# A change to a kernel

A Trainium2 kernel in Tile. Each change is traced through the code before it is run; then its result is given, and at the end why.

## The inputs

From the reference program:

~~~python
D_MODEL = 1024
BATCH = 1
SEQ = 512
DEPTH = 2
DEC_BATCH = 8
DEC_SEQ = 1
PAST_LEN = 4096
PAGE_SIZE = 128
N_MIXERS = 2
N_CHUNK_LAYERS = (DEPTH + N_MIXERS - 1) // N_MIXERS
N_DELTA_LAYERS = DEPTH // N_MIXERS
CHUNK = 128
D_A = 2 * D_MODEL
H_A = 8
HD_A = D_A // H_A
H_B = 8
DK = 128
DV = 128
KEY_DIM = H_B * DK
VAL_DIM = H_B * DV
QKV_DIM = 2 * KEY_DIM + VAL_DIM
B_IN_DIM = QKV_DIM + VAL_DIM + 2 * H_B
CONV_W = 4
DELTA_CHUNK = 64
D_FF = ((8 * D_MODEL + 3 * 256 - 1) // (3 * 256)) * 256
EPS = 1e-6
kernel_name = "hybrid_chunkmlp_gdn_decode_step"
_drawn_inputs = setup_inputs
def setup_inputs(seed: int = 0) -> dict:
    key = jax.random.key(seed)
    ks = jax.random.split(key, 24)
    f32 = jnp.float32
    NA, NB = N_CHUNK_LAYERS, N_DELTA_LAYERS
    def nrm(k, shape, scale):
        return jax.random.normal(k, shape, f32) * scale
    def gain(k, shape):
        return 1.0 + 0.05 * jax.random.normal(k, shape, f32)
    dt = jnp.exp(jax.random.uniform(ks[16], (NB, H_B), f32, math.log(1e-3), math.log(1e-1)))
    return {
        'x_prompt': nrm(ks[0], (BATCH, SEQ, D_MODEL), 1.0),
        'x_sample': nrm(ks[1], (DEC_BATCH, DEC_SEQ, D_MODEL), 1.0),
        'state_delta': nrm(ks[2], (NB, DEC_BATCH, H_B, DK, DV), 0.1),
        'state_conv': nrm(ks[3], (NB, DEC_BATCH, CONV_W - 1, QKV_DIM), 1.0),
        'norm_mix': gain(ks[4], (DEPTH, D_MODEL)),
        'norm_ffn': gain(ks[5], (DEPTH, D_MODEL)),
        'norm_final': gain(ks[6], (D_MODEL,)),
        'a_w_in': nrm(ks[7], (NA, D_MODEL, 2 * D_A), D_MODEL ** -0.5),
        'a_v_norm': gain(ks[8], (NA, D_A)),
        'a_w_spatial': nrm(ks[9], (NA, H_A, CHUNK, CHUNK), 0.5 * CHUNK ** -0.5),
        'a_b_spatial': 1.0 + 0.1 * jax.random.normal(ks[10], (NA, H_A, CHUNK), f32),
        'a_w_out': nrm(ks[11], (NA, D_A, D_MODEL), 0.5 * D_A ** -0.5),
        'b_w_in': nrm(ks[12], (NB, D_MODEL, B_IN_DIM), D_MODEL ** -0.5),
        'b_w_conv': nrm(ks[13], (NB, CONV_W, QKV_DIM), CONV_W ** -0.5),
        'b_a_log': jnp.log(jax.random.uniform(ks[14], (NB, H_B), f32, 1.0, 16.0)),
        'b_dt_bias': dt + jnp.log(-jnp.expm1(-dt)),
        'b_o_norm': gain(ks[15], (NB, DV)),
        'b_w_out': nrm(ks[17], (NB, VAL_DIM, D_MODEL), 0.5 * VAL_DIM ** -0.5),
        'ffn_w_in': nrm(ks[18], (DEPTH, D_MODEL, 2 * D_FF), D_MODEL ** -0.5),
        'ffn_w_out': nrm(ks[19], (DEPTH, D_FF, D_MODEL), 0.5 * D_FF ** -0.5),
    }
def setup_inputs(seed=0):
    import zlib
    import numpy as np
    out = dict(_drawn_inputs(seed))
    spreads = {}
    factors = {'b_o_norm': 3.707}
    for name, (base, spread) in spreads.items():
        noise = np.random.default_rng([zlib.crc32(name.encode()), seed]).standard_normal(out[name].shape)
        drawn = base * np.exp(spread * noise) if base else spread * noise
        out[name] = __import__('jax').numpy.asarray(drawn.astype(out[name].dtype))
    for name, factor in factors.items():
        out[name] = (out[name] * factor).astype(out[name].dtype)
    return out
~~~

## The kernel

This version passes the check below. Parts that the changes do not touch are left out, as marked.

~~~python
from contextlib import ExitStack
import concourse.bass as bass
import concourse.tile as tile
from concourse import mybir
from concourse.masks import make_identity
from concourse._compat import with_exitstack
F32 = mybir.dt.float32
F32R = mybir.dt.float32r
I32 = mybir.dt.int32
AF = mybir.ActivationFunctionType
ALU = mybir.AluOpType
PSUM = bass.MemoryType.PSUM
P = 128
D = 1024
KD = D // P
DA = 2048
DFF = 2816
NF = DFF // P
H = 8
C = 128
NCH = 4
T = 512
NS = 8
TT = T + NS
QKV = 3072
GATE0 = 3072
BA0 = 4096
EPS = 1e-6
EARLY = 2
BIG = 1e30
HALF = ((0, 256), (256, 264))
PARTS = (((0, P), (P, P)), ((0, P), (P, P), (2 * P, NS)))
# ... lines 33 to 40 left out
):
    nc = tc.nc
    cst = ctx.enter_context(tc.tile_pool(name="cst", bufs=1))
    big = ctx.enter_context(tc.tile_pool(name="big", bufs=1))
    wraw = ctx.enter_context(tc.tile_pool(name="wraw", bufs=4))
    wspl = ctx.enter_context(tc.tile_pool(name="wspl", bufs=4))
    t1p = ctx.enter_context(tc.tile_pool(name="t1p", bufs=6))
    t2p = ctx.enter_context(tc.tile_pool(name="t2p", bufs=6))
    sm = ctx.enter_context(tc.tile_pool(name="sm", bufs=2))
    sc = ctx.enter_context(tc.tile_pool(name="sc", bufs=3))
    mmp = ctx.enter_context(tc.tile_pool(name="mmp", bufs=3, space=PSUM))
    axp = ctx.enter_context(tc.tile_pool(name="axp", bufs=3, space=PSUM))
    sxp = ctx.enter_context(tc.tile_pool(name="sxp", bufs=2, space=PSUM))
    uid = [0]
    def nm(s):
        uid[0] += 1
        return f"{s}{uid[0]}"
    def region(i, shape, name, dt=F32):
        return big.tile(shape, dt, tag=f"R{i}", name=nm(name))
    def regions(i, name, dt=F32):
        return big.tile([P, 2, 8 * TT], dt, tag=f"D{i}", name=nm(name))
    def part(t, i, n):
        return t[:, i, :n * P].rearrange("p (a b) -> p a b", a=n)
    def t1(shape=(P, 264)):
        return t1p.tile(list(shape), F32, tag="t1", name=nm("t1_"))
    def t2(shape=(P, 528)):
        return t2p.tile(list(shape), F32, tag="t2", name=nm("t2_"))
    def small(shape, name):
        return sm.tile(list(shape), F32, tag=name, name=nm(name))
    def mmps():
        return mmp.tile([P, 512], F32, tag="mm", name=nm("mm"))
    def axps():
        return axp.tile([P, 512], F32, tag="ax", name=nm("ax"))
    def sxps():
        return sxp.tile([P, 512], F32, tag="sx", name=nm("sx"))
    def sc2():
        return sc.tile([P, 4, P], F32, tag="sc2", name=nm("sc2_"))
    V, S, G, PE = nc.vector, nc.scalar, nc.gpsimd, nc.tensor
    ones = cst.tile([P, P], F32, name="ones")
    G.memset(ones, 1.0)
    mhalf = cst.tile([P, 1], F32, name="mhalf")
    G.memset(mhalf, -0.5)
    warm = cst.tile([P, 1], F32, name="warm")
    S.activation(warm, ones[:, 0:1], AF.Gelu_apprx_tanh)
    ident = cst.tile([P, P], F32, name="ident")
    make_identity(nc, ident)
    def const_load(ap, shape, name):
        t = cst.tile(list(shape), F32, name=name)
        nc.sync.dma_start(t, ap)
        return t
    def rsqrt(s, n, p=P):
        if n <= 4:
            y = sm.tile([P, 4], F32, tag="rs_p", name=nm("rs_p"), bufs=4)[:p, :n]
            G.tensor_tensor(y, s, mhalf[:p].to_broadcast((p, n)), ALU.pow)
            return y
        if n <= 32:
            y = sm.tile([P, 32], F32, tag="rs_y", name=nm("rs_y"), bufs=4)[:p, :n]
            u = sm.tile([P, 32], F32, tag="rs_u", name=nm("rs_u"))[:p, :n]
        else:
            y, u = t1()[:p, :n], t1()[:p, :n]
        yi = y.bitcast(I32)
        V.tensor_scalar(yi, s.bitcast(I32), 1, None, ALU.logical_shift_right)
        V.tensor_scalar(yi, yi, -1, 0x5F1FFFF9, ALU.mult, ALU.add)
        V.scalar_tensor_tensor(u, y, -0.375 * 0.703952253, y, ALU.mult, ALU.mult)
        V.tensor_tensor(u, u, s, ALU.mult)
        V.scalar_tensor_tensor(y, u, 0.375 * 0.703952253 * 2.38924456, y, ALU.add, ALU.mult)
        V.scalar_tensor_tensor(u, y, 64.0 / 9.0, y, ALU.mult, ALU.mult)
        V.tensor_tensor(u, u, s, ALU.mult)
        V.scalar_tensor_tensor(u, u, -10.0 / 3.0, u, ALU.add, ALU.mult)
        V.scalar_tensor_tensor(y, u, 5.0, y, ALU.add, ALU.mult)
        return y
    def load_raw(src, nk, parts=1):
        raw = wraw.tile([P, 8, P], F32, tag="raw", name=nm("raw"))
        n = nk // parts
        for i in range(0, nk, n):
            nc.sync.dma_start(raw[:, i:i + n, :], src[:, i:i + n, :])
        return raw
    def split_w(raw, nk, eng=None, parts=1):
        w = wspl.tile([P, 2, 8, P], F32R, tag="wsp", name=nm("wsp"))
        n = nk // parts
        for i in range(0, nk, n):
            r, hi = raw[:, i:i + n, :], w[:, 0, i:i + n, :]
            S.copy(hi, r)
            (eng or V).tensor_tensor(w[:, 1, i:i + n, :], r, hi.bitcast(F32), ALU.subtract)
        return w
    def weights(src, nk=KD, eng=None):
        return split_w(load_raw(src, nk), nk, eng)
    steps = {}
    done = [0]
    wide = [True]
    def after(n, step):
        steps.setdefault(done[0] + n, []).append(step)
    def mm3(w, nk, act, h, add=True):
        ps = products(w, nk, act, h, add)
        done[0] += 1
        for step in steps.pop(done[0], ()):
            step()
        return ps
    def pin(ins):
        tc.keep_in_program_order(ins)
    def products(w, nk, act, h, add):
        c0, n = HALF[h]
        ps = mmps()
# ... lines 144 to 156 left out
        return ps
    def split_act(tmp, act, k, c0, n, eng=None):
        hi = act[:, 0, k, c0:c0 + n]
        S.copy(hi, tmp)
        (eng or G).tensor_tensor(act[:, 1, k, c0:c0 + n], tmp, hi.bitcast(F32), ALU.subtract)
    class Norm:
        def __init__(self):
            self.acc = sm.tile([P, TT], F32, tag="sqacc", name=nm("sqacc"), bufs=1)
            self.r = None
            self.rest = {}
        def add(self, x, k, h, eng=None, split=False):
            c0, n = HALF[h]
            a = self.acc[:, c0:c0 + n]
            if k == 0:
                S.activation(a, x[:, k, c0:c0 + n], AF.Square)
            else:
                t = t1()[:, :n]
                S.activation(t, x[:, k, c0:c0 + n], AF.Square)
                if split and k == KD - 1:
                    self.rest[h] = t
                    return
                (eng or V).tensor_tensor(a, a, t, ALU.add)
# ... lines 179 to 192 left out
        def finish(self, h, at=1):
            c0, n = HALF[h]
            dg = []
            def reduce():
                r = self.factors(h)
                for i, (o, w) in enumerate(PARTS[h]):
                    dg.append(t1()[:w, :w])
                    V.tensor_scalar(dg[i], ident[:w, :w], r[:w, i:i + 1], None, ALU.mult)
            def spread():
                rb = axps()
                for i, (o, w) in enumerate(PARTS[h]):
                    pin(
                        PE.matmul(rb[:, o:o + w], lhsT=ones[:w, :], rhs=dg[i], start=True, stop=True))
                if self.r is None:
                    self.r = sm.tile([P, TT], F32, tag="rbc", name=nm("rbc"), bufs=1)
                S.copy(self.r[:, c0:c0 + n], rb[:, :n])
            after(at, reduce)
            after(at + 1, spread)
        def scaled(self, ps, h):
            c0, n = HALF[h]
            t = t1()[:, :n]
            V.tensor_tensor(t, ps[:, :n], self.r[:, c0:c0 + n], ALU.mult)
            return t
    class Feed:
        def __init__(self, x, gain, region, name, after=None):
            self.x, self.gain, self.region, self.name, self.after = x, gain, region, name, after
            self.act = self.norm = None
        def __call__(self, k, h, eng=None):
            self.split(k, h)
            self.square(k, h, eng)
        def split(self, k, h):
            if self.act is None:
                self.act = act_pair(self.region, self.name)
                self.norm = Norm()
            c0, n = HALF[h]
            xs = self.x[:, k, c0:c0 + n]
            hi = self.act[:, 0, k, c0:c0 + n]
            gk = self.gain[:, k:k + 1]
            S.activation(hi, xs, AF.Copy, scale=gk)
            V.scalar_tensor_tensor(self.act[:, 1, k, c0:c0 + n], xs, gk, hi.bitcast(F32), ALU.mult, ALU.subtract)
            if self.after:
                self.after(k, h)
        def square(self, k, h, eng=None, at=1):
            self.norm.add(self.x, k, h, V if k >= 6 else eng)
            if k == KD - 1:
                self.norm.finish(h, at)
    def act_pair(i, name):
        return regions(i, name, F32R).rearrange("p a (k t) -> p a k t", k=8)
    def out_proj(w_out, k0, nk, act, x, xin=None, then=None, early=((), ()), halves=(0, 1), tail=2):
        ws, first = dict(early[0]), dict(early[1])
        order = [(j, h) for h in range(2) for j in ws] + [(n, h) for n in range(len(ws), 8 - tail) for h in range(2)]
        for j, h in order + [(j, h) for h in halves for j in range(8 - tail, 8)]:
            if j not in ws:
                ws[j] = weights(w_out[j][:, k0:k0 + nk, :], nk)
            c0, w = HALF[h]
            ps = mm3(ws[j], nk, act, h, False) if h or j not in first else first[j]
            dst = x[:, j, c0:c0 + w]
            V.tensor_tensor(dst, ps[:, :w], (xin(j)[:, c0:c0 + w] if xin else dst), ALU.add)
            if wide[0] and not h:
                V.tensor_tensor(dst, ps[:, w:], dst, ALU.add)
            if then:
                then(j, h)
    ps = mmps()
    for i in range(14):
        PE.matmul(ps[:, :P], lhsT=ones, rhs=ones, start=True, stop=True)
    x = region(0, [P, KD, TT], "x")
    gmix = const_load(g_mix, (P, 2, KD), "gmix")
    raw0 = []
    for h in range(2):
        c0, n = HALF[h]
        for q in range(0, KD, 2):
            nc.sync.dma_start(x[:, q:q + 2, c0:c0 + n], x_in[:, q:q + 2, c0:c0 + n])
            if (h, q) in ((0, 0), (0, 6)):
                raw0.append(load_raw(a_w_in[16 + len(raw0)], KD, 2 if q == 0 else 1))
    gv = const_load(a_gv, (P, 16), "gv")
    w00 = const_load(a_w00.partition_broadcast(P), (P, 16), "w00")
# ... lines 269 to 271 left out
    feed = Feed(x, gmix[:, 0], 1, "hn")
    w0 = []
    for h in range(2):
        for k in range(KD):
            if k in (1, 7) and not h:
                w0.append(split_w(raw0[len(w0)], KD, V, 2 if k == 1 else 1))
            feed.split(k, h)
    hn, norm = feed.act, feed.norm
    misc = region(7, [P, 4160], "misc")
    wsT = misc[:, 0:1024].rearrange("p (g t) -> p g t", g=8)
    bb = misc[:, 1024:2048].rearrange("p (g t) -> p g t", g=8)
    wsm = misc[:, 2048:3072].rearrange("p (g t) -> p g t", g=8)
    nc.sync.dma_start(wsm, a_wsT)
    nc.sync.dma_start(bb, a_b.partition_broadcast(P))
    G.affine_select(wsT, wsm, [[0, 8], [1, C]], ALU.is_ge, 0.0, base=0, channel_multiplier=-1)
    vtm56 = regions(5, "vtm")
    vtm = [vtm56[:, i, :2 * DA].rearrange("p (c d) -> p c d", c=2) for i in range(2)]
    vs = misc[:, 3072:3200].rearrange("p (n b) -> p n b", n=16)
    ssv = small([P, 8, NCH], "ssv")
    def transposed(u, vf):
        for j in range(2):
            G.tensor_copy(vs[:, 2 * u + j, :], vf[j][:, T:TT])
        for c in range(NCH):
            ps = axps()
            for j in range(2):
                PE.transpose(ps[:, j * P:(j + 1) * P], vf[j][:, c * C:(c + 1) * C], ident)
            dst = vtm[c // 2][:, c % 2, u * 256:(u + 1) * 256]
            V.tensor_copy(dst, ps[:, :256])
            S.activation(t1()[:, :256], ps[:, :256], AF.Square, accum_out=ssv[:, u, c:c + 1])
    for u in range(8):
        ws = [weights(a_w_in[16 + 2 * u + j], eng=V) if u else w0[j] for j in range(2)]
        vf = [t2(), t2()]
        order = ((0, 0), (1, 0), (0, 1), (1, 1))
        for j, h in order:
            c0, nn = HALF[h]
            ps = mm3(ws[j], KD, hn, h)
            if u > 1:
                S.activation(vf[j][:, c0:c0 + nn], norm.scaled(ps, h), AF.Gelu_apprx_tanh)
            else:
                V.tensor_copy(vf[j][:, c0:c0 + nn], ps[:, :nn])
        if not u:
            for h in range(2):
                for k in range(KD):
                    feed.square(k, h, V, 1 + 2 * h)
            vf0 = vf
            continue
        if u == 1:
            for v in (vf0, vf):
                for j, h in order:
                    c0, nn = HALF[h]
                    f = v[j][:, c0:c0 + nn]
                    V.tensor_tensor(f, f, norm.r[:, c0:c0 + nn], ALU.mult)
                    S.activation(f, f, AF.Gelu_apprx_tanh)
            transposed(0, vf0)
        transposed(u, vf)
    sv = small([P, NCH], "sv")
    V.tensor_reduce(sv, ssv.rearrange("p u c -> p c u"), mybir.AxisListType.X, ALU.add)
    V.tensor_scalar(sv, sv, 1.0 / DA, EPS, ALU.mult, ALU.add)
    rv = rsqrt(sv, NCH)
    for c in range(NCH):
        v_c = vtm[c // 2][:, c % 2, :]
        if c % 2:
            S.activation(v_c, v_c, AF.Copy, scale=rv[:, c:c + 1])
        else:
            V.tensor_scalar(v_c, v_c, rv[:, c:c + 1], None, ALU.mult)
    sq16 = t1()[:, :128].rearrange("p (n b) -> p n b", n=16)
    G.tensor_tensor(sq16, vs, vs, ALU.mult)
    svs = small([P, NS], "svs")
    V.tensor_reduce(svs, sq16.rearrange("p n b -> p b n"), mybir.AxisListType.X, ALU.add)
    ps = axps()
    PE.matmul(ps[:, :NS], lhsT=ones, rhs=svs, start=True, stop=True)
    V.tensor_scalar(svs, ps[:, :NS], 1.0 / DA, EPS, ALU.mult, ALU.add)
    rvs = rsqrt(svs, NS)
    G.tensor_tensor(vs, vs, rvs[:, None, :].to_broadcast((P, 16, NS)), ALU.mult)
    G.tensor_tensor(vs, vs, gv[:, :, None].to_broadcast((P, 16, NS)), ALU.mult)
    nc.sync.dma_start(chunk_v, vs)
    mixs = misc[:, 3200:3328].rearrange("p (n b) -> p n b", n=16)
    G.tensor_tensor(mixs, vs, w00[:, :, None].to_broadcast((P, 16, NS)), ALU.mult)
    G.tensor_tensor(mixs, mixs, b00[:, :, None].to_broadcast((P, 16, NS)), ALU.add)
    feed = Feed(x, gffn[:, 0], 1, "hf")
    for half in range(2):
        mid = act_pair(3, "mid")
        ws = {}
        for k, h in [(k, h) for k in range(6) for h in range(2)] + [(6, 0), (7, 0), (6, 1), (7, 1)]:
            if True:
                if k not in ws:
                    ws[k] = weights(a_w_in[half * 8 + k])
                n = half * 8 + k
                c0, nn = HALF[h]
                ps = mm3(ws[k], KD, hn, h)
                ug = norm.scaled(ps, h)
                S.activation(ug, ug, AF.Gelu_apprx_tanh)
                px = axps()
                for i in range(2):
                    PE.matmul(px[:, i * C:(i + 1) * C], lhsT=vtm[h][:, i, n * P:(n + 1) * P], rhs=wsT[:, n // 2, :], start=True, stop=True)
                m = t1()
                V.scalar_tensor_tensor(
                    m[:, :256].rearrange("p (c t) -> p c t", c=2), px[:, :256].rearrange("p (c t) -> p c t", c=2),
                    gv[:, n:n + 1], bb[:, n // 2, None, :].to_broadcast((P, 2, C)), ALU.mult, ALU.add)
                if h:
                    G.tensor_copy(m[:, 256:264], mixs[:, n, :])
                V.tensor_tensor(m[:, :nn], m[:, :nn], ug, ALU.mult)
                split_act(m[:, :nn], mid, k, c0, nn)
        out_proj(a_w_out, half * 8, 8, mid, x, then=feed if half else None)
    def ffn(layer, x, feed, then):
        w_in, w_out = f_w_in[layer], f_w_out[layer]
        hf, norm = feed.act, feed.norm
        for c0f, nk in ((0, 8), (8, 8), (16, 6)):
            mid = act_pair(3, "fm")
            for k in range(nk):
                wg = weights(w_in[c0f + k])
                sg = []
                for h in range(2):
# ... lines 385 to 397 left out
    def spill(k, h):
        if h:
            nc.sync.dma_start(x_d[:, k, :], x[:, k, :])
# ... lines 401 to 417 left out
    cs = cst.tile([P, 24, NS], F32, name="cs")
# ... lines 419 to 435 left out
    def stream(n):
        i = order.index(n)
        for j in order[i:i + 2]:
            if j not in ready:
                ready[j] = weights(b_w_in[j], eng=V)
        return ready[n]
    bas = t2()
    for h in range(2):
        c0, nn = HALF[h]
        ps = mm3(wba, KD, hb, h)
        V.tensor_tensor(bas[:16, c0:c0 + nn], ps[:16, :nn], norm.r[:16, c0:c0 + nn], ALU.mult)
    cum = t1()[:, :C]
    G.affine_select(cum, ones, [[1, C]], ALU.is_ge, 0.0, base=0, channel_multiplier=-1)
    ba = small([P, 16, 5], "ba")
    G.memset(ba, 0.0)
    ps = axps()
    for c in range(NCH):
        PE.transpose(ps[:, c * 16:(c + 1) * 16], bas[:16, c * C:(c + 1) * C], ident[:16, :16])
    V.tensor_copy(ba[:, :, 0:4], ps[:, 0:64].rearrange("p (c e) -> p e c", c=4))
    ps = axps()
    PE.transpose(ps[:NS, 0:16], bas[:16, T:TT], ident[:16, :16])
    V.tensor_copy(ba[:NS, :, 4], ps[:NS, 0:16])
    ax = small([P, H, 5], "ax")
    V.tensor_tensor(ax, ba[:, 8:16, :], dtb[:, :, None].to_broadcast((P, H, 5)), ALU.add)
    sp = small([P, H, 5], "sp")
    V.scalar_tensor_tensor(sp, ax, -1.0, ax, ALU.mult, ALU.max)
    beta = cst.tile([P, H, 5], F32, name="beta")
    ea = small([P, H], "ea")
    S.activation(ea, alog, AF.Exp)
    S.activation(sp, sp, AF.Exp, scale=-1.0)
    S.activation(beta, ba[:, 0:8, :], AF.Exp, scale=-1.0)
    S.activation(sp, sp, AF.Ln, bias=1.0)
    V.tensor_scalar(beta, beta, 1.0, None, ALU.add)
    lnb = small([P, H, 5], "lnb")
    S.activation(lnb, beta, AF.Ln)
    V.reciprocal(beta, beta)
    V.tensor_scalar(lnb, lnb, -1.0, -BIG, ALU.mult, ALU.max)
    V.scalar_tensor_tensor(sp, ax, 0.0, sp, ALU.max, ALU.add)
    g = cst.tile([P, H, 5], F32, name="g")
    V.scalar_tensor_tensor(g, sp, -1.0, ea[:, :, None].to_broadcast((P, H, 5)), ALU.mult, ALU.mult)
    ps = axps()
    PE.matmul(ps[:, 0:32], lhsT=cum, rhs=g[:, :, 0:4], start=True, stop=True)
    PE.matmul(ps[:, 32:64], lhsT=ones, rhs=g[:, :, 0:4], start=True, stop=True)
    rows = cst.tile([P, 3, 32], F32, name="rows")
    gc = rows[:, 0]
    V.tensor_copy(gc, ps[:, 0:32])
    gcb = cst.tile([P, 32], F32, name="gcb")
    V.tensor_tensor(gcb.rearrange("p (h c) -> p h c", c=4), gc.rearrange("p (h c) -> p h c", c=4), lnb[:, :, 0:4], ALU.add)
    ngc = cst.tile([P, 32], F32, name="ngc")
    V.tensor_scalar(ngc, gc, -1.0, None, ALU.mult)
    egl = cst.tile([P, H, NCH], F32, name="egl")
    S.activation(egl.rearrange("p h c -> p (h c)"), ps[:, 32:64], AF.Exp)
    kdec = cst.tile([P, 32], F32, name="kdec")
    V.tensor_tensor(kdec, ps[:, 32:64], gc, ALU.subtract)
    S.activation(kdec, kdec, AF.Exp)
    S.activation(rows[:, 1], gc, AF.Exp)
    V.scalar_tensor_tensor(rows[:, 2].rearrange("p (h c) -> p h c", c=4), rows[:, 1].rearrange("p (h c) -> p h c", c=4), -1.0, beta[:, :, 0:4], ALU.mult, ALU.mult)
    ps = axps()
    PE.transpose(ps[:96, :C], rows.rearrange("p a b -> p (a b)"), ident)
    rsb = t1()
    S.copy(rsb[:96, :C], ps[:96, :C])
    nc.sync.dma_start(rows_d, rsb[:96, :C])
    rows_v = rows_d.rearrange("(a h c) t -> a h c t", a=3, c=NCH)
    smp = small([NS, 3, H], "smp")
    S.activation(smp[:, 0], g[:NS, :, 4], AF.Exp)
    V.tensor_copy(smp[:, 1], beta[:NS, :, 4])
    V.tensor_tensor(smp[:, 2], smp[:, 0], smp[:, 1], ALU.mult)
    nc.sync.dma_start(smp_d, smp)
    smb = cst.tile([P, NS, 3, H], F32, name="smb")
    nc.sync.dma_start(smb, smp_d.partition_broadcast(P))
    egb = smb[:, :, 0]
    def decay(t, hd, keep, sign, base):
        t4 = t[:, 4 * hd:4 * hd + 4]
        nc.sync.dma_start(t4, rows_v[0, hd].partition_broadcast(P))
        G.affine_select(t4, t4, [[0, 4], [-sign, C]], keep, sign * BIG, base=0, channel_multiplier=sign)
    def decay_exp(t, q0, sign, bias):
        for q in range(q0, q0 + 16):
            S.activation(t[:, q], t[:, q], AF.Exp, bias=bias[:, q:q + 1], scale=sign)
    L = region(7, [P, 32, P], "L")
    def row_bcast(kind, hd):
        t = t2((P, NCH, C))
        nc.sync.dma_start(t, rows_v[kind, hd].partition_broadcast(P))
        return t
    def conv_tile(w, n, dst, y=None):
        raw = t2()
        V.memset(raw[:, 0:3], 0.0)
        for h in range(2):
            c0, nn = HALF[h]
            ps = mm3(w, KD, hb, h)
            V.tensor_tensor(raw[:, 3 + c0:3 + c0 + nn], ps[:, :nn], norm.r[:, c0:c0 + nn], ALU.mult)
        nc.sync.dma_start(cv_new[:, n, :], raw[:, 512:523])
        y = y if y is not None else t2()[:, :TT]
        S.activation(y[:, :T], raw[:, 0:T], AF.Copy, scale=wc[:, n, 0:1])
        S.copy(y[:, T:TT], cs[:, n, :])
        for j, m in ((1, T), (2, T), (3, TT)):
            V.scalar_tensor_tensor(y[:, :m], raw[:, j:j + m], wc[:, n, j:j + 1], y[:, :m], ALU.mult, ALU.add)
        S.activation(dst if dst is not None else y, y, AF.Silu)
        return y
    r56 = regions(5, "r56")
    r5, r6 = r56[:, 0], r56[:, 1]
    knT = r5[:, 0:4096].rearrange("p (h t) -> p h t", h=H)
    vsf = r5[:, 4096:4160].rearrange("p (h b) -> p h b", h=H)
    kt = r6[:, 0:4096].rearrange("p (q d) -> p q d", q=32)
    gts = r6[:, 4096:4160].rearrange("p (h b) -> p h b", h=H)
    def gate_tile(hd):
        w = stream(24 + hd)
        gt = t2()
        for h in range(2):
            c0, nn = HALF[h]
            S.activation(gt[:, c0:c0 + nn], norm.scaled(mm3(w, KD, hb, h), h), AF.Silu)
        G.tensor_copy(gts[:, hd, :], gt[:, T:TT])
        nc.sync.dma_start(gate_d[:, hd, :], gt[:, :TT])
    def lanes(ps):
        return ps.rearrange("p (c t) -> p c t", c=4)
    kqs = cst.tile([P, 2, H, NS], F32, name="kqs")
    r34 = regions(3, "r34")
    kcs = r34[:, 0].rearrange("p (h t) -> p h t", h=H)
    kns = region(0, [P, H, NCH, C], "kns")
    def key_tile(hd):
        q0 = hd * 4
        kc = conv_tile(stream(8 + hd), 8 + hd, None, kcs[:, hd, :])
        G.tensor_copy(kqs[:, 0, hd, :], kc[:, T:TT])
        kn = kns[:, hd]
        def normalise():
            pk = axps()
            ssk = small([P, NCH], "ssk")
            for c in range(NCH):
                pin(PE.transpose(pk[:, c * C:(c + 1) * C], kc[:, c * C:(c + 1) * C], ident))
            jk = t1()
            for c in range(NCH):
                S.activation(jk[:, :C], pk[:, c * C:(c + 1) * C], AF.Square, accum_out=ssk[:, c:c + 1])
            V.tensor_scalar(ssk, ssk, EPS, None, ALU.add)
            rk = rsqrt(ssk, 4)
            V.tensor_tensor(kn, lanes(pk), rk[:, :, None].to_broadcast((P, NCH, C)), ALU.mult)
        def back():
            ps = axps()
            for c in range(NCH):
                pin(PE.transpose(ps[:, c * C:(c + 1) * C], kn[:, c], ident))
            S.copy(knT[:, hd, :], ps)
            for c in range(NCH):
                S.activation(kt[:, q0 + c], kn[:, c], AF.Copy, scale=kdec[:, q0 + c:q0 + c + 1])
            if hd >= 6:
                lower(hd)
        after(2, normalise)
        after(4 if hd < 7 else 3, back)
    def lower(hd):
        q0 = hd * 4
        ps = axps()
        for c in range(NCH):
            kk = knT[:, hd, c * C:(c + 1) * C]
            PE.matmul(ps[:, c * C:(c + 1) * C], lhsT=kk, rhs=kk, start=True, stop=True)
        V.tensor_tensor(L[:, q0:q0 + 4], lanes(ps), L[:, q0:q0 + 4], ALU.mult)
    for hd in range(H):
        key_tile(hd)
        if hd < 4:
            decay(L, 2 * hd, ALU.is_gt, 1, 0)
            decay(L, 2 * hd + 1, ALU.is_gt, 1, 0)
        if hd in (2, 4):
            decay_exp(L, 8 * hd - 16, -1.0, gcb)
        if hd >= 5:
            lower(2 * (hd - 5))
            lower(2 * (hd - 5) + 1)
    gate_tile(0)
    gate_tile(1)
    inv = region(0, [P, 4160], "inv")
    W = inv[:, 0:1024].rearrange("p (a b) -> p a b", a=32)
    X = inv[:, 1024:2048].rearrange("p (a b) -> p a b", a=32)
    Xc = inv[:, 2048:3072].rearrange("p (a b) -> p a b", a=32)
    Zc = inv[:, 3072:4096].rearrange("p (a b) -> p a b", a=32)
    Lv = L.rearrange("p q j -> p j q")
    for b in range(4):
        o = 32 * b
        V.transpose(W[o:o + 32], Lv[o:o + 32, o:o + 32, :])
    G.memset(X, 0.0)
    G.memset(inv[:, 1024:2048:33], 1.0)
    tmp = sc2().rearrange("p a b -> p (a b)")
    for j in range(31):
        n, m = 31 - j, j + 1
        tm = tmp[:, 256 * (j % 2):256 * (j % 2) + n * m].rearrange("p (a b) -> p a b", a=n)
        V.tensor_tensor(tm, W[:, j, j + 1:32, None].to_broadcast((P, n, m)), X[:, j, None, 0:m].to_broadcast((P, n, m)), ALU.mult)
        V.tensor_tensor(X[:, j + 1:32, 0:m], X[:, j + 1:32, 0:m], tm, ALU.subtract)
    V.transpose(Xc, X.rearrange("p i c -> p c i"))
    V.transpose(Zc, X)
    Xb, Zb = part(r34, 0, 32), part(r34, 1, 32)
    for hd in range(H):
        G.memset(Zb[:, 4 * hd:4 * hd + 4], 0.0)
        G.memset(Xb[:, 4 * hd:4 * hd + 4], 0.0)
    for b in range(4):
        o = 32 * b
        S.copy(Xb[o:o + 32, :, o:o + 32], Xc[o:o + 32].rearrange("p c q -> p q c"))
        V.tensor_copy(Zb[o:o + 32, :, o:o + 32], Zc[o:o + 32].rearrange("p c q -> p q c"))
    for hd in range(2, 5):
        gate_tile(hd)
    q_f = region(0, [P, H, TT], "q")
    def query_conv(hd):
        qc = q_f[:, hd, :]
        conv_tile(stream(hd), hd, qc)
        G.tensor_copy(kqs[:, 1, hd, :], qc[:, T:TT])
    def merge(hd):
        bank = axps if hd % 2 else sxps
        Lq, Xq, Zq = (t[:, hd * 4:hd * 4 + 4] for t in (L, Xb, Zb))
        qab = sc2().rearrange("p a b -> p (a b)")
        qa = qab[:, :256].rearrange("p (a q j) -> p a q j", a=2, q=4)
        G.memset(qa, 0.0)
        pq = bank()[:, 0:128].rearrange("p (q j) -> p q j", q=4)
        for a in range(2):
            o, e = 64 * a, 64 * a + 32
            for c in range(NCH):
                PE.matmul(pq[o:e, c], lhsT=Lq[:, c, o:e], rhs=Zq[:, c, e:e + 32], start=True, stop=True)
            V.tensor_copy(qa[o:e, a], pq[o:e])
        ps = bank()
        pz = ps[:, 0:128].rearrange("p (q j) -> p q j", q=4)
        px = ps[:, 128:256].rearrange("p (q j) -> p q j", q=4)
        for a in range(2):
            o, e = 64 * a, 64 * a + 32
            for c in range(NCH):
                PE.matmul(pz[o:e, c], lhsT=Xq[:, c, o:e], rhs=qa[:, a, c], start=True, stop=True)
                PE.matmul(px[o:e, c], lhsT=qa[:, a, c], rhs=Xq[:, c, o:e], start=True, stop=True)
        for a in range(2):
            o, e = 64 * a, 64 * a + 32
            zz = Zq[o:e, :, e:e + 32]
            V.tensor_tensor(zz, zz, pz[o:e], ALU.subtract)
            xx = Xq[e:e + 32, :, o:e]
            V.tensor_tensor(xx, xx, px[o:e], ALU.subtract)
        ps = bank()
        pv = ps[:64, 0:256].rearrange("p (q j) -> p q j", q=4)
        zr = Zq[:, :, 64:128]
        for c in range(NCH):
            PE.matmul(pv[:, c], lhsT=Lq[:, c, 0:64], rhs=zr[:, c], start=True, stop=True)
        qb = qab[:, 256:].rearrange("p (q j) -> p q j", q=4)
        G.memset(qb[64:128], 0.0)
        S.copy(qb[0:64], pv)
        ps = bank()
        pv = ps[:64, 0:256].rearrange("p (q j) -> p q j", q=4)
        for c in range(NCH):
            PE.matmul(pv[:, c], lhsT=Xq[:, c, 0:64], rhs=qb[:, c], start=True, stop=True)
        V.tensor_tensor(zr[0:64], zr[0:64], pv, ALU.subtract)
    AT = L
    for hd in range(H):
        merge(hd)
        decay(AT, hd, ALU.is_ge, -1, 0)
        if hd % 2:
            query_conv(hd // 2)
    bv = r34[:, 0, :32 * P].rearrange("p (c h d) -> p c h d", c=NCH, h=H)
    for gr in range(2):
        decay_exp(AT, 16 * gr, 1.0, ngc)
    def query_post(hd):
        qc = q_f[:, hd, :]
        ps = axps()
        for c in range(NCH):
            PE.transpose(ps[:, c * C:(c + 1) * C], qc[:, c * C:(c + 1) * C], ident)
        for c in range(NCH):
            cc = slice(c * C, (c + 1) * C)
            S.activation(ps[:, cc], ps[:, cc], AF.Square, accum_out=ssq[:, hd, c:c + 1])
        ps = axps()
        for c in range(NCH):
            cc = slice(c * C, (c + 1) * C)
            PE.matmul(ps[:, cc], lhsT=knT[:, hd, cc], rhs=qc[:, cc], start=True, stop=True)
        a4 = AT[:, hd * 4:hd * 4 + 4, :]
        V.tensor_tensor(a4, lanes(ps), a4, ALU.mult)
        er = row_bcast(1, hd).rearrange("p c t -> p (c t)")
        V.tensor_tensor(qc[:, :T], qc[:, :T], er, ALU.mult)
    def value_tile(hd):
        vc = conv_tile(stream(16 + hd), 16 + hd, None)
        G.tensor_copy(vsf[:, hd, :], vc[:, T:TT])
        ps = axps()
        for c in range(NCH):
            PE.transpose(ps[:, c * C:(c + 1) * C], vc[:, c * C:(c + 1) * C], ident)
        V.tensor_tensor(bv[:, :, hd, :], lanes(ps), beta[:, hd, 0:4, None].to_broadcast((P, NCH, P)), ALU.mult)
    ssq = cst.tile([P, H, NCH], F32, name="ssq")
    rqs = cst.tile([P, H, NCH], F32, name="rqs")
    rq2 = cst.tile([P, H, NCH], F32, name="rq2")
    Sd = cst.tile([P, H, P], F32, name="Sd")
    def q_scale(gr):
        hs = slice(4 * gr, 4 * gr + 4)
        s16 = ssq[:, hs].rearrange("p h c -> p (h c)")
        r16 = rqs[:, hs].rearrange("p h c -> p (h c)")
        V.tensor_scalar(s16, s16, EPS, None, ALU.add)
        V.tensor_scalar(r16, rsqrt(s16, 16), float(P) ** -0.5, None, ALU.mult)
        V.tensor_tensor(rq2[:, hs], rqs[:, hs], rqs[:, hs], ALU.mult)
    def scan_step(gr, c):
        cc = slice(c * C, (c + 1) * C)
        hs = slice(4 * gr, 4 * gr + 4)
        heads = list(enumerate(range(4 * gr, 4 * gr + 4)))
        o_c = bv[:, c, hs, :]
        rhs, S4 = o_c, Sd[:, hs, :]
        po = None
        if c:
            ps = sxps()
            for i, hd in heads:
                PE.matmul(ps[:, i * P:(i + 1) * P], lhsT=knT[:, hd, cc], rhs=Sd[:, hd, :], start=True, stop=True)
            rhs = sc2()
            for i, hd in heads:
                V.scalar_tensor_tensor(rhs[:, i], ps[:, i * P:(i + 1) * P], rows[:, 2, hd * 4 + c:hd * 4 + c + 1], o_c[:, i], ALU.mult, ALU.add)
            po = sxps()
            for i, hd in heads:
                PE.matmul(po[:, i * P:(i + 1) * P], lhsT=q_f[:, hd, cc], rhs=Sd[:, hd, :], start=(i == 0), stop=False, skip_group_check=True)
            for i, hd in heads:
                S.activation(Sd[:, hd], Sd[:, hd], AF.Copy, scale=egl[:, hd, c:c + 1])
        ps = sxps()
        for i, hd in heads:
            PE.matmul(ps[:, i * P:(i + 1) * P], lhsT=Zb[:, hd * 4 + c, :], rhs=rhs[:, i, :], start=True, stop=True)
        vn = sc2()
        S.copy(vn, lanes(ps))
        ps = sxps()
        for i, hd in heads:
            PE.matmul(ps[:, i * P:(i + 1) * P], lhsT=kt[:, hd * 4 + c, :], rhs=vn[:, i, :], start=True, stop=True)
        if c:
            V.tensor_tensor(S4, S4, lanes(ps), ALU.add)
        else:
            V.tensor_copy(S4, lanes(ps))
        po = po or sxps()
        for i, hd in heads:
            PE.matmul(po[:, i * P:(i + 1) * P], lhsT=AT[:, hd * 4 + c, :], rhs=vn[:, i, :], start=not c, stop=True, skip_group_check=True)
        so = small([P, 4], "so")
        jk = sc2()
        for i in range(4):
            S.activation(jk[:, i], po[:, i * P:(i + 1) * P], AF.Square, accum_out=so[:, i:i + 1])
        V.tensor_tensor(so, so, rq2[:, hs, c], ALU.mult)
        V.tensor_scalar(so, so, 1.0 / P, EPS, ALU.mult, ALU.add)
        ro = rsqrt(so, 4)
        V.tensor_tensor(ro, ro, rqs[:, hs, c], ALU.mult)
        V.tensor_tensor(o_c, lanes(po), ro[:, :, None].to_broadcast((P, 4, P)), ALU.mult)
    def sample_norm(gr):
        hs = slice(4 * gr, 4 * gr + 4)
        kq = kqs[:, :, hs, :]
        sq = t1()[:, :64]
        V.tensor_tensor(sq.rearrange("p (a h b) -> p a h b", a=2, h=4), kq, kq, ALU.mult)
        ps = axps()
        PE.matmul(ps[:, :64], lhsT=ones, rhs=sq, start=True, stop=True)
        skq = small([P, 64], "skq")
        V.tensor_scalar(skq, ps[:, :64], EPS, None, ALU.add)
        r = rsqrt(skq, 64).rearrange("p (a h b) -> p a h b", a=2, h=4)
        V.tensor_tensor(kqs[:, 0, hs], kqs[:, 0, hs], r[:, 0], ALU.mult)
        V.scalar_tensor_tensor(kqs[:, 1, hs], kqs[:, 1, hs], float(P) ** -0.5, r[:, 1], ALU.mult, ALU.mult)
    pkq = cst.tile([P, H, NS, 2], F32, name="pkq")
    states = []
    def sample_load():
        hd, i = divmod(len(states), 2)
        st = t2()[:, :512].rearrange("p (b v) -> p b v", b=4)
        nc.sync.dma_start(st, st_delta[4 * i:4 * i + 4, hd].rearrange("b k v -> k b v"))
        states.append(st)
    def sample_step():
        hd, i = divmod(len(states) - 1, 2)
        ps = axps()
        for b in range(4):
            pin(PE.matmul(ps[:, 2 * b:2 * b + 2], lhsT=states[-1][:, b, :], rhs=kqs[:, :, hd, 4 * i + b], start=True, stop=True))
        V.tensor_copy(pkq[:, hd, 4 * i:4 * i + 4], ps[:, :8].rearrange("p (b a) -> p b a", a=2))
        if len(states) < 2 * H:
            sample_load()
    def sample_finish(gr):
        hs = slice(4 * gr, 4 * gr + 4)
        ef, bf, ebf = (smb[:, :, a, hs].rearrange("p b h -> p h b") for a in range(3))
        pk, pq = pkq[:, hs, :, 0], pkq[:, hs, :, 1]
        def cell():
            return t1()[:, :32].rearrange("p (h b) -> p h b", h=4)
        def total(t):
            ps = axps()
            PE.matmul(ps[:, :32], lhsT=ones, rhs=t.rearrange("p h b -> p (h b)"), start=True, stop=True)
            return ps[:, :32].rearrange("p (h b) -> p h b", h=4)
# ... lines 796 to 804 left out
        ps = axps()
# ... lines 806 to 812 left out
        ro = rsqrt(so, 32).rearrange("p (h b) -> p h b", h=4)
        V.scalar_tensor_tensor(pk, pk, go, ro, ALU.mult, ALU.mult)
    for hd in range(4):
        query_post(hd)
# ... lines 817 to 830 left out
    for hd in range(4, 8):
        value_tile(hd)
    q_scale(1)
    def o_post(h):
        c0 = HALF[h][0]
        for p in range(4):
            pair = slice(2 * p, 2 * p + 2)
            gt = t2()[:, :512].rearrange("p (h t) -> p h t", h=2)
            nc.sync.dma_start(gt, gate_d[:, pair, c0:c0 + 256])
            pt = axps()
            for j in range(2):
                for i in range(2):
                    o = (2 * j + i) * C
                    PE.transpose(pt[:, o:o + C], bv[:, 2 * h + i, 2 * p + j, :], ident)
            V.scalar_tensor_tensor(gt, pt.rearrange("p (h t) -> p h t", h=2), go, gt, ALU.mult, ALU.mult)
            hi = ob[:, 0, pair, c0:c0 + 256]
            S.copy(hi, gt)
            V.tensor_tensor(ob[:, 1, pair, c0:c0 + 256], gt, hi.bitcast(F32), ALU.subtract)
    scan_step(1, 0)
    gate_tile(5)
# ... lines 851 to 856 left out
    o_post(0)
    wo = [(j, weights(b_w_out[j])) for j in range(EARLY)]
    scan_step(1, 2)
    first = [(j, mm3(w, KD, ob, 0)) for j, w in wo]
    scan_step(1, 3)
    nc.sync.dma_start(nd_prompt, Sd)
    o_post(1)
    hi = ob[:, 0, :, T:TT]
    S.copy(hi, gts)
    V.tensor_tensor(ob[:, 1, :, T:TT], gts, hi.bitcast(F32), ALU.subtract)
    x = region(0, [P, KD, TT], "x2")
    xt = {}
    def xin(n):
        if n not in xt:
            xt[n] = t2()
            nc.sync.dma_start(xt[n][:, :TT], x_d[:, n, :])
        return xt[n]
    feed = Feed(x, gffn[:, 1], 5, "hf")
    out_proj(b_w_out, 0, 8, ob, x, xin=xin, then=feed, early=(wo, first))
    wide[0] = True
    fin, xg = Norm(), []
    def last(k, h):
        if not xg:
            xg.append(region(7, [P, KD, TT], "xg"))
        c0, n = HALF[h]
        fin.add(x, k, h, V, split=True)
        S.activation(xg[0][:, k, c0:c0 + n], x[:, k, c0:c0 + n], AF.Copy, scale=gfin[:, k:k + 1])
        if k < KD - 1:
            return
        if h:
            def store():
                r = fin.r[:, None, c0:c0 + n]
                for k0, k1, eng in ((0, 2, V), (2, 5, G), (5, 8, G)):
                    y = xg[0][:, k0:k1, c0:c0 + n]
                    eng.tensor_tensor(y, y, r.to_broadcast((P, k1 - k0, n)), ALU.mult)
                    nc.sync.dma_start(y_b[:, k0:k1, :], y)
            fin.finish(h)
            after(2, store)
        else:
            pts = []
            for half in range(2):
                for i in range(2):
                    pt = (mmps, sxps)[half]()
                    for k2 in range(4):
                        pin(PE.transpose(pt[:, k2 * P:(k2 + 1) * P], xg[0][:, 4 * half + k2, i * P:(i + 1) * P], ident))
                    pts.append((half, i, pt))
                if not half:
                    r = fin.factors(h)
            for half, i, pt in pts:
                yt = t2()[:, :512]
                if i:
                    S.activation(yt, pt, AF.Copy, scale=r[:, i:i + 1])
                else:
                    V.tensor_scalar(yt, pt, r[:, i:i + 1], None, ALU.mult)
                (nc.scalar if i else nc.sync).dma_start(y_a[i * P:(i + 1) * P, 512 * half:512 * half + 512], yt)
    def new_states(hd, i, n):
        bs = slice(4 * i, 4 * i + 4)
        t = []
        def load():
            st, db = sc2(), sc2()
            nc.sync.dma_start(st, st_delta[bs, hd].rearrange("b k v -> k b v"))
            nc.sync.dma_start(db, dl_d[hd, bs].partition_broadcast(P))
            t.extend((st, db))
        def update():
            st, db = t
            pin(G.tensor_tensor(st, st, egb[:, bs, hd:hd + 1].to_broadcast((P, 4, P)), ALU.mult))
            for b in range(4):
                V.scalar_tensor_tensor(st[:, b], db[:, b], kqs[:, 0, hd, 4 * i + b:4 * i + b + 1], st[:, b], ALU.mult, ALU.add)
            nc.sync.dma_start(nd_sample[bs, hd].rearrange("b k v -> k b v"), st)
        after(n, load)
        after(n + 3, update)
    for hd in range(H):
# ... lines 929 to 931 left out
def kernel(**inputs):
# ... lines 933 to 936 left out
    def cc(a):
        return np.ascontiguousarray(a)
    i = {k: np.asarray(v) for k, v in inputs.items()}
    xa = np.concatenate([i["x_prompt"].reshape(T, D), i["x_sample"].reshape(NS, D)], axis=0)
    def wt(w):
        k, n = w.shape
        return cc(w.reshape(k // P, P, n // P, P).transpose(2, 1, 0, 3))
    arrays = {
# ... lines 945 to 949 left out
        "g_fin": cc(i["norm_final"].reshape(KD, P).T),
        "a_w_in": wt(i["a_w_in"][0]),
        "a_gv": cc(i["a_v_norm"][0].reshape(16, P).T),
        "a_wsT": cc(i["a_w_spatial"][0].transpose(2, 0, 1)),
# ... lines 954 to 977 left out
    args = [nc.dram_tensor(f"in_{k}", a.shape, mybir.dt.from_np(a.dtype), kind="ExternalInput").ap() for k, a in arrays.items()]
    args += [nc.dram_tensor(f"out_{k}", s, F32, kind="ExternalOutput").ap() for k, s in outs.items()]
# ... lines 980 to 997 left out
~~~

## The check

Each version is built for the chip and then run in the instruction-level simulator with its race detector on. The run must end, and the outputs must be finite and agree with the reference within bounds. A version can fail by a data race, a semaphore race, a deadlock, NaN or inf, wrong values, a read of memory that it has not written, or a refusal by the build. The simulator fills memory that was never written with NaN and refuses most reads of bytes that still belong to an earlier tile. Tile gives a tile its slot at its first write; tiles of one tag take their slots in the order in which the code first writes them, while other ready work may be reordered; a deadlock over slots is found when the kernel is built. The race detector takes semaphore waits and drains, with what follows from them, as order. Queue order serves between TensorE's matmuls and transposes, except in the row-tile case below; on another engine it does not order a compute instruction's write after an earlier compute instruction's read, whatever the distance. It also counts as data races, when nothing orders them, two engines on one PSUM bank and 32-partition quadrant, reads included; two matmuls from different row tiles of one tiling mode into one bank and quadrant; and two Pool instructions in which different Q7 cores both read or both write the same 16 partitions, the cores being counted from each operand's start partition. A wait on an engine's compute instruction covers its earlier compute instructions. Most reads of SBUF or PSUM bytes last written under another tensor's name are refused, padding included.

## Change 1, to the kernel above

~~~diff
--- before.py
+++ after.py
@@ -299,7 +299,7 @@
             V.tensor_copy(dst, ps[:, :256])
             S.activation(t1()[:, :256], ps[:, :256], AF.Square, accum_out=ssv[:, u, c:c + 1])
     for u in range(8):
-        ws = [weights(a_w_in[16 + 2 * u + j], eng=V) if u else w0[j] for j in range(2)]
+        ws = nxt if u == 1 else [weights(a_w_in[16 + 2 * u + j]) if u else w0[j] for j in range(2)]
         vf = [t2(), t2()]
         order = ((0, 0), (1, 0), (0, 1), (1, 1))
         for j, h in order:
@@ -310,6 +310,7 @@
             else:
                 V.tensor_copy(vf[j][:, c0:c0 + nn], ps[:, :nn])
         if not u:
+            nxt = [weights(a_w_in[18 + j]) for j in range(2)]
             for h in range(2):
                 for k in range(KD):
                     feed.square(k, h, V, 1 + 2 * h)
@@ -508,6 +509,8 @@
         t4 = t[:, 4 * hd:4 * hd + 4]
         nc.sync.dma_start(t4, rows_v[0, hd].partition_broadcast(P))
         G.affine_select(t4, t4, [[0, 4], [-sign, C]], keep, sign * BIG, base=0, channel_multiplier=sign)
+        if sign > 0:
+            V.tensor_tensor(t4, t4, gcb[:, 4 * hd:4 * hd + 4, None].to_broadcast((P, 4, C)), ALU.subtract)
     def decay_exp(t, q0, sign, bias):
         for q in range(q0, q0 + 16):
             S.activation(t[:, q], t[:, q], AF.Exp, bias=bias[:, q:q + 1], scale=sign)
@@ -551,29 +554,32 @@
     r34 = regions(3, "r34")
     kcs = r34[:, 0].rearrange("p (h t) -> p h t", h=H)
     kns = region(0, [P, H, NCH, C], "kns")
+    def square_sums(y, bank):
+        sq = t2()[:, :T]
+        S.activation(sq, y[:, :T], AF.Square)
+        ps = bank()
+        for c in range(NCH):
+            pin(PE.matmul(ps[:, c:c + 1], lhsT=sq[:, c * C:(c + 1) * C], rhs=ones[:, 0:1], start=True, stop=True))
+        return ps[:, :NCH]
     def key_tile(hd):
         q0 = hd * 4
         kc = conv_tile(stream(8 + hd), 8 + hd, None, kcs[:, hd, :])
         G.tensor_copy(kqs[:, 0, hd, :], kc[:, T:TT])
         kn = kns[:, hd]
         def normalise():
+            ssk = small([P, NCH], "ssk")
+            V.tensor_scalar(ssk, square_sums(kc, sxps), EPS, None, ALU.add)
+            rk = rsqrt(ssk, 4)
             pk = axps()
-            ssk = small([P, NCH], "ssk")
             for c in range(NCH):
                 pin(PE.transpose(pk[:, c * C:(c + 1) * C], kc[:, c * C:(c + 1) * C], ident))
-            jk = t1()
-            for c in range(NCH):
-                S.activation(jk[:, :C], pk[:, c * C:(c + 1) * C], AF.Square, accum_out=ssk[:, c:c + 1])
-            V.tensor_scalar(ssk, ssk, EPS, None, ALU.add)
-            rk = rsqrt(ssk, 4)
             V.tensor_tensor(kn, lanes(pk), rk[:, :, None].to_broadcast((P, NCH, C)), ALU.mult)
         def back():
             ps = axps()
             for c in range(NCH):
                 pin(PE.transpose(ps[:, c * C:(c + 1) * C], kn[:, c], ident))
             S.copy(knT[:, hd, :], ps)
-            for c in range(NCH):
-                S.activation(kt[:, q0 + c], kn[:, c], AF.Copy, scale=kdec[:, q0 + c:q0 + c + 1])
+            V.tensor_tensor(kt[:, q0:q0 + 4], kn, kdec[:, q0:q0 + 4, None].to_broadcast((P, NCH, C)), ALU.mult)
             if hd >= 6:
                 lower(hd)
         after(2, normalise)
@@ -590,8 +596,9 @@
         if hd < 4:
             decay(L, 2 * hd, ALU.is_gt, 1, 0)
             decay(L, 2 * hd + 1, ALU.is_gt, 1, 0)
-        if hd in (2, 4):
-            decay_exp(L, 8 * hd - 16, -1.0, gcb)
+        if hd == 4:
+            for q in (0, 16):
+                S.activation(L[:, q:q + 16], L[:, q:q + 16], AF.Exp, scale=-1.0)
         if hd >= 5:
             lower(2 * (hd - 5))
             lower(2 * (hd - 5) + 1)
@@ -620,10 +627,11 @@
     for hd in range(H):
         G.memset(Zb[:, 4 * hd:4 * hd + 4], 0.0)
         G.memset(Xb[:, 4 * hd:4 * hd + 4], 0.0)
-    for b in range(4):
-        o = 32 * b
-        S.copy(Xb[o:o + 32, :, o:o + 32], Xc[o:o + 32].rearrange("p c q -> p q c"))
-        V.tensor_copy(Zb[o:o + 32, :, o:o + 32], Zc[o:o + 32].rearrange("p c q -> p q c"))
+    for q in range(0, 32, 8):
+        for b in range(4):
+            o = 32 * b
+            S.copy(Xb[o:o + 32, q:q + 8, o:o + 32], Xc[o:o + 32, :, q:q + 8].rearrange("p c q -> p q c"))
+            V.tensor_copy(Zb[o:o + 32, q:q + 8, o:o + 32], Zc[o:o + 32, :, q:q + 8].rearrange("p c q -> p q c"))
     for hd in range(2, 5):
         gate_tile(hd)
     q_f = region(0, [P, H, TT], "q")
@@ -681,12 +689,7 @@
         decay_exp(AT, 16 * gr, 1.0, ngc)
     def query_post(hd):
         qc = q_f[:, hd, :]
-        ps = axps()
-        for c in range(NCH):
-            PE.transpose(ps[:, c * C:(c + 1) * C], qc[:, c * C:(c + 1) * C], ident)
-        for c in range(NCH):
-            cc = slice(c * C, (c + 1) * C)
-            S.activation(ps[:, cc], ps[:, cc], AF.Square, accum_out=ssq[:, hd, c:c + 1])
+        V.tensor_copy(ssq[:, hd], square_sums(qc, axps))
         ps = axps()
         for c in range(NCH):
             cc = slice(c * C, (c + 1) * C)
@@ -886,10 +889,10 @@
         if h:
             def store():
                 r = fin.r[:, None, c0:c0 + n]
-                for k0, k1, eng in ((0, 2, V), (2, 5, G), (5, 8, G)):
-                    y = xg[0][:, k0:k1, c0:c0 + n]
-                    eng.tensor_tensor(y, y, r.to_broadcast((P, k1 - k0, n)), ALU.mult)
-                    nc.sync.dma_start(y_b[:, k0:k1, :], y)
+                for k0 in range(0, KD, 2):
+                    y = xg[0][:, k0:k0 + 2, c0:c0 + n]
+                    V.tensor_tensor(y, y, r.to_broadcast((P, 2, n)), ALU.mult)
+                    nc.sync.dma_start(y_b[:, k0:k0 + 2, :], y)
             fin.finish(h)
             after(2, store)
         else:
~~~

### Trace

1. The hunks in order.
 - u loop: `nxt = [weights(a_w_in[18 + j]) ...]` is built at the end of u = 0's products and used at u = 1. Tags raw and wsp, 4 buffers each. `eng=V` is dropped.
 - `decay`: for sign > 0 a Vector subtract of `gcb` from four blocks of L.
 - `square_sums` is new: a t2 tile, a bank from sx or ax, four matmuls of one column each. `normalise` uses it, and loses a t1 tile and four accumulating activations.
 - `back`: `kt` is written by one Vector multiply instead of four ScalarE copies.
 - Key loop: two 16-block exponentials at hd == 4 replace `decay_exp` at 2 and 4.
 - Xb/Zb copies are cut into groups of 8 blocks.
 - `query_post`: `ssq` comes from `square_sums`; transposes are removed.
 - `store`: four Vector pieces of two instead of one Vector and two Pool pieces.

2. Weights. At u = 0, `ws` is `w0[0], w0[1]`, since `if u else w0[j]` applies. `nxt` then loads indices 18 and 19; the old code at u = 1 computed 16 + 2 + j = 18, 19. At u = 2 the list loads 20, 21; at u = 7, 30, 31. `split_w` has `(eng or V)`, so the engine is unchanged. Slots: `raw0` takes two raw and `w0` two wsp; `nxt` takes the third and fourth of each. u = 2 needs a fifth and sixth of each: the raw ones are freed when `split_w` has read `raw0`, the wsp ones when the four u = 0 products have read `w0`. These precede in program order and need nothing later, so no slot cycle arises.

3. Does the earlier load disturb the norm steps? The counter `done` moves only in `mm3`. After u = 0 it stands at 4 more; `finish(0, 1)` sets reduce and spread at +1, +2, and `finish(1, 3)` at +3, +4. u = 1 has four products, so both halves of `norm.r` exist before `V.tensor_tensor(f, f, norm.r[...])`. `weights` does not touch the counter.

4. The decay algebra. Old: exp(-L + gcb[q]). New: L becomes L - gcb[q], then exp(-(L - gcb[q])), which is the same. The column slice `gcb[:, 4 * hd:4 * hd + 4, None]` covers blocks q = 4hd..4hd+3, the index the old bias used. The masked value is 1e30; subtracting `gcb` leaves a huge positive number, unless `gcb` itself is huge. `lnb` is clipped below at -1e30, giving at most 2e30 when subtracted, finite in fp32; exp of its negative is 0. No inf.

5. Does the AT call take the subtract too? There `sign` is -1, so `if sign > 0` skips it, and `decay_exp(AT, ..., 1.0, ngc)` still applies its bias. `gcb` is a constant tile written before any `decay` call. The new Vector operands have shape (128, 4, 128), both in SBUF from partition 0, so quadrants agree. The chain DMA, Pool select, Vector subtract, ScalarE exp lies on one named tile, L, and Tile's dependency tracking orders it.

6. Timing of the exponentials. `decay` runs for hd 0..3, heads 0,1 up to 6,7, so all 32 blocks are subtracted by the end of hd = 3. At hd == 4 the slices 0:16 and 16:32 are each exponentiated once. The first `lower` in the loop is at hd = 5 (heads 0, 1), then 2..5 by hd = 7; heads 6 and 7 go through `back`, later. Could a queued `back` call `lower` before hd = 4? Only with `hd >= 6`, so no. Each element is exponentiated once, before it is multiplied.

7. `square_sums` values. `kc` is `kcs[:, hd, :]`, channels on partitions and tokens along the free axis, fully written by `conv_tile`. `sq[:, :512]` is wholly written by the activation. A matmul computes lhsT.T @ rhs, so lhsT = sq[:, 128 tokens] with rhs = `ones[:, 0:1]` gives, on each token partition, the sum over 128 channels. That is what the transpose with `accum_out` gave. Output column c is one fp32 word, four columns of one bank.

8. Is `start=True` four times in one bank harmful? The Trainium skill's PSUM page says the first-matmul flag clears written-bits over the bank and quadrants but not data. Nothing accumulates here, so columns 0..2 keep their sums. Only `ps[:, :NCH]` is read, all four columns written.

9. Slots in `normalise`. It runs inside the next tile's second `mm3`: there the live t2 tiles are that tile's `raw` (or `gt` in `gate_tile(0)` for hd = 7) and `sq`, well under 6. One sx bank of 2 is held until the `ssk` read; then `pk` takes an ax bank. `merge` and `scan_step`, which take several sx banks, begin after hd = 7's steps have run. The pinned order is program order, in which each wait points backwards, so no cycle.

10. `ssk` is a (128, 4) tile written by `V.tensor_scalar` from PSUM, one PSUM input. `rsqrt` with n = 4 then runs on Pool, from SBUF, so Pool does not touch PSUM. `rk` is ready before `kn` is written.

11. `back`: `kn` is `kns[:, hd]`, (128, 4, 128); `kt[:, q0:q0 + 4]` matches and `kdec[:, q0:q0 + 4, None]` scales block c by column q0 + c, as before. The last `back` (hd = 7, +3) fires in `gate_tile(1)`'s first product, before `inv` claims tag R0, so `kn` is still live.

12. Block copies. `Xc` has axes p, c, q; `Xc[o:o + 32, :, q:q + 8]` rearranged is (32, 8, 32), equal to `Xb[o:o + 32, q:q + 8, o:o + 32]`. First trip q = 0, b = 0; middle q = 16, b = 2 has o = 64; last q = 24, b = 3 covers blocks 24..31, partitions 96..127. All 32 blocks are covered. The Pool memsets of the same tiles precede by tracked writes.

13. `query_post`. The square reads `qc` before the later `V.tensor_tensor(qc[:, :T], qc[:, :T], er, ...)`; that write-after-read crosses engines on one tile and Tile puts the wait. `ssq[:, hd]` is (128, 4), matching the bank slice. `q_scale` reads it afterwards with the same meaning. One ax bank is held briefly, then a second for the scores, of 3. The interleaving with heads 4..7 sits in lines left out (817 to 830); each call adds only one t2 tile that is free after four matmuls.

14. `store`: k0 = 0, 2, 4, 6 covers k 0..7 without overlap; `r.to_broadcast((P, 2, n))` fits y of (128, 2, 264). Each DMA follows its Vector write through tracking. In-place elementwise reads and writes the same addresses. No wait goes missing with the Pool pieces.

15. Weighing. No tag gains a buffer or a size, so space does not grow. The riskiest new access is `square_sums`, with its extra t2 and pinned matmuls; step 7's contraction and step 9's live count close it. Unseen interleaving around `query_post` keeps some doubt. The forecast is that the version will pass.

Verdict before the run: it passes the check (chance of passing: 89 in 100).

### Result

The version passed the check. It also gave the right result on a Trainium2 chip.

## Why change 1 passed

A near version produced NaN or inf:

~~~text
NonfiniteError: dt.float32@sx1313_10773_set:[[512, 128], [1, 128]]_acted has 2267 nonfinite elements, 13.836669921875%
~~~

From that version to this one:

~~~diff
--- before.py
+++ after.py
@@ -510,5 +510,5 @@
         nc.sync.dma_start(t4, rows_v[0, hd].partition_broadcast(P))
         G.affine_select(t4, t4, [[0, 4], [-sign, C]], keep, sign * BIG, base=0, channel_multiplier=sign)
-        if t is L:
+        if sign > 0:
             V.tensor_tensor(t4, t4, gcb[:, 4 * hd:4 * hd + 4, None].to_broadcast((P, 4, C)), ALU.subtract)
     def decay_exp(t, q0, sign, bias):
~~~

It holds because the new subtract applies only to the lower-triangle pass. It could most easily have broken in `decay`, since `AT = L` makes the later buffer the same Python object. The second set of calls, `decay(AT, hd, ALU.is_ge, -1, 0)`, therefore passes the very tile that a test `t is L` accepts. `if sign > 0` rejects it, because `sign` is -1 there. This rule comes from the code.

In the near version the subtract also ran on AT. `decay_exp(AT, 16 * gr, 1.0, ngc)` then adds `ngc`, so the exponent becomes gc_i - 2·gc_j - lnb_j instead of gc_i - gc_j. `g` is minus a product of two positive quantities, so gc falls along the chunk, and -2·gc_j can make the exponent large and positive, so that values built on AT overflow.

The message names a set of [512, 128] by [1, 128] on an `sx` tile that ScalarE read: 2267 of 16384 elements, the printed 13.84 per cent. 2267 is not a multiple of 128, so the nonfinite values are not just whole rows of 128; with `_acted` in the name, the overflow likely arose after AT, in the square. The likely reader is the activation of `po[:, i * P:(i + 1) * P]` with `AF.Square` in `scan_step`, after the product with `lhsT=AT[:, hd * 4 + c, :]`. The `S.copy(vn, lanes(ps))` there reads 512 columns, which fits less well.

The trace in hindsight. Step 5 decided it: `if sign > 0` skips the AT call. It gave the right line but did not mention `AT = L`, the alias that makes the choice of test matter, and step 15 ranked `square_sums` as the riskier access. Step 13 rested partly on left-out lines for the later `query_post` calls; the pass settles that the build found no slot deadlock and the simulator no race there. Steps 2 and 9, on slot counts, are borne out the same way, and the chip's right result is reported separately.

To carry over. When a change adds a step to a helper shared by two passes and guards it by tile identity, look for an alias such as `AT = L`, and work out the exponent for each call that the guard lets through.
